# A change to a kernel

A Trainium2 kernel in raw Bass. Each change is traced through the code before it is run; then its result is given, and at the end why.

## The inputs

From the reference program:

~~~python
D_MODEL = 1024
BATCH = 1
SEQ = 256
DEPTH = 1
MIX_WIDTH = 256
CONV_K = 3
GMLP_GROUPS = 4
GMLP_CHUNK = 128
HEAD_DIM = 64
SB_HEADS = MIX_WIDTH // HEAD_DIM
FOX_HEADS = MIX_WIDTH // HEAD_DIM
Q_BLOCK = 128
N_BRANCH = 4
FFN_HIDDEN = -(-8 * D_MODEL // (3 * 256)) * 256
EPS = 1e-6
IN_SPLIT_SIZES = (MIX_WIDTH, MIX_WIDTH, MIX_WIDTH, 2 * MIX_WIDTH, MIX_WIDTH, MIX_WIDTH, MIX_WIDTH,
                  MIX_WIDTH, MIX_WIDTH, MIX_WIDTH, FOX_HEADS, N_BRANCH * D_MODEL)
N_IN = sum(IN_SPLIT_SIZES)
GRID_W = 64
CTX_LEN = 256
N_HEADS = 8
HEAD_DIM_2 = D_MODEL // 16
QK_W = N_HEADS * 2 * HEAD_DIM_2
V_W = N_HEADS * 2 * HEAD_DIM_2
ATTN_SCALE = HEAD_DIM_2 ** -0.5
ROT_FREQS = HEAD_DIM_2 // 4
ROPE_BASE = 10000.0
LAMBDA_STD = 0.1
F_GROUPS = 4
F_GROUP_DIM = D_MODEL // 8
F_W = F_GROUPS * F_GROUP_DIM
Q_OFF = 0
K_OFF = Q_OFF + QK_W
V_OFF = K_OFF + QK_W
F_OFF = V_OFF + V_W
GA_OFF = F_OFF + F_W
GF_OFF = GA_OFF + D_MODEL
PROJ_W = GF_OFF + D_MODEL
N_GROUPS = 4
def setup_inputs(seed=0):
    out = dict(first_inputs(seed))
    for name, value in second_inputs(seed + 1).items():
        if name != "x":
            out[name + "_2"] = value
    return out
def setup_inputs(seed=0):
    import zlib
    import numpy as np
    out = dict(_drawn_inputs(seed))
    spreads = {}
    factors = {'gmlp_ln_g': 5.027,
     'gmlp_ln_b': 8.0,
     'fox_q_norm_g': 7.164,
     'fox_k_norm_g': 6.886,
     'b_mod_2': 3.91,
     'norm1_g_2': 8.0,
     'norm2_g_2': 7.775,
     'lam_q1_2': 64.0,
     'lam_k1_2': 64.0,
     'lam_q2_2': 6.037,
     'lam_k2_2': 5.57,
     'subln_g_2': 8.0,
     'b_router_group_2': 8.0,
     'b_router_expert_2': 8.0,
     'final_g_2': 8.15}
    for name, (base, spread) in spreads.items():
        noise = np.random.default_rng([zlib.crc32(name.encode()), seed]).standard_normal(out[name].shape)
        drawn = base * np.exp(spread * noise) if base else spread * noise
        out[name] = __import__('jax').numpy.asarray(drawn.astype(out[name].dtype))
    for name, factor in factors.items():
        out[name] = (out[name] * factor).astype(out[name].dtype)
    return out
~~~

## The kernel

This version passes the check below. Parts that the changes do not touch are left out, as marked.

~~~python
from contextlib import ExitStack
import numpy as np
import concourse.bass as bass
from concourse import mybir
F32 = mybir.dt.float32
F32R = mybir.dt.float32r
ALU = mybir.AluOpType
ACT = mybir.ActivationFunctionType
AX = mybir.AxisListType
P = 128
D = 1024
SEQ = 256
KT = D // P
TT = SEQ // P
MIX = 256
# ... lines 16 to 19 left out
HD = 64
HEADS2 = 8
# ... lines 22 to 26 left out
EPS = 1e-6
NEG = -1e30
COL = 512
# ... lines 30 to 70 left out
    at, start = {}, 0
    for name, a in parts.items():
        at[name] = (start, a.shape[1])
        start += a.shape[1]
    return np.concatenate(list(parts.values()), 1).astype(np.float32), at
TABLES, TABLE_AT = shape_tables()
# ... lines 77 to 83 stand in the diff
    def cols(w, start, n=COL):
        return w[:, start:start + n].rearrange("(k p) n -> p k n", p=P)
    w_in, w_ffn, w_in2, w_mod = a["w_in"][0], a["w_ffn_in"][0], a["w_in_2"][0], a["w_mod_2"][0]
    out = [("in", cols(w_in, s, min(COL, GATE_RAW - s))) for s in W_IN_STARTS]
    out += [("gate", cols(w_in, GATE_RAW + COL * i)) for i in range(8)]
    wb = a["w_branch"][0].rearrange("n c d -> (n c) d")
    out += [("branch", cols(wb, COL * h)) for h in range(2)]
    out += [("out1", cols(a["w_out"][0], COL * h)) for h in range(2)]
    wo = a["w_ffn_out"][0]
    def ffn(kind, i):
# ... lines 94 to 96 left out
        return kind, cols(w_ffn, COL * i + (FFN if kind == "ffn_u" else 0), n)
    mod = [("mod_T", cols(w_mod, D * part + COL * h)) for part in (0, 1, 3, 4) for h in range(2)]
# ... lines 99 to 105 left out
    for name, start, n in (("q", Q_OFF, 2), ("k", K_OFF, 2), ("v", V_OFF, 2), ("f", F_OFF, 1), ("g2", GA_OFF, 4)):
        out += [(name, cols(w_in2, start + COL * i)) for i in range(n)]
    out.append(("fo", a["w_four_out_2"][0].rearrange("(k p) n -> p k n", p=P)))
    out.append(("mod_g1", cols(w_mod, 2 * D)))
    out += [("ao", cols(a["w_attn_out_2"][0], COL * h)) for h in range(2)]
    out.append(("mod_g1", cols(w_mod, 2 * D + COL)))
    out += [("out2", cols(a["w_out_2"][0], COL * h)) for h in range(2)]
    out += [("mod_g2", cols(w_mod, 5 * D + COL * h)) for h in range(2)]
    gate, up, down = (a[f"w_exp_{n}_2"][0] for n in ("gate", "up", "down"))
    out.append(("eg", cols(gate[0], 0)))
    for e in range(NEXP):
        out.append(("eu", cols(up[e], 0)))
        if e + 1 < NEXP:
            out.append(("eg", cols(gate[e + 1], 0)))
# ... lines 120 to 123 left out
    for c, (name, src) in enumerate(chunks):
# ... lines 125 to 149 left out
def block_pair_kernel(nc, a, out):
    chunks = plan_chunks(a)
    pieces, units, units_of = plan_units(chunks)
    index = {}
# ... lines 154 to 157 left out
    with ctx:
        def sb(name, shape, dt=F32):
            return ctx.enter_context(nc.sbuf_tensor(name, shape, dt))
        sems = {}
        def sem(name):
            if name not in sems:
                sems[name] = ctx.enter_context(nc.semaphore(name))
            return sems[name]
        ring = sb("ring", [P, RING * SLOT])
        tables = sb("tables_sb", [P, RESIDENT])
        x = sb("x_sb", [P, TT, D])
        w_hi = sb("w_hi", [P, UNITS * UNIT], F32R)
        w_lo = sb("w_lo", [P, UNITS * UNIT], F32R)
        acts = sb("acts", [P, 10240], F32R)
        arena = sb("arena", [P, 19456])
# ... lines 173 to 179 stand in the diff
        modT = sb("modT", [P, 4, KT, 2])
        silu_c = sb("silu_c", [P, KT, 2])
        crowded = sb("crowded", [1, 1], mybir.dt.int32)
        half_root = sb("half_root", [P, 16])
        st = sb("st", [P, 416])
        PG = ctx.enter_context(nc.psum_tensor("gemm_ps", [P, 4, 512], F32))
        PM = ctx.enter_context(nc.psum_tensor("mix_ps", [P, 4, 512], F32))
# ... lines 187 to 200 left out
        def feat(name, j=0):
            s, _ = ROWS[name]
            return feat_cols[:, s + j:s + j + 1]
# ... lines 204 to 212 left out
        FQK = at(10248, TT, 512)
# ... lines 214 to 223 left out
        TMP = at(14872, TT, COL)
# ... lines 225 to 230 left out
        V2 = at(6144, 4, D)
        SG2 = at(10240, TT, 2 * D)
        O = at(14336, TT, D)
        FN = at(14336, TT, COL)
        DT = at(15360, 2, 512)
        PP = at(16384, 2, 2, 512)
        RAW = at(16384, 2, 2, SEQ)
        ROT = at(17408, 2, 2, SEQ)
        AA = at(18432, 2, 512)
# ... lines 240 to 244 left out
        Y = at(2048, TT, D)
        XN3 = at(4096, TT, D)
        G2 = at(6144, D)
        JUNK3 = at(0, D)
        TF2 = at(8192, KT, SEQ)
# ... lines 250 to 267 left out
        four = acts[:, 8192:10240].rearrange("p (h k q) -> p h k q", h=2, k=4)
# ... lines 269 to 276 left out
        ds = st[:, 160:208]
# ... lines 278 to 295 left out
        def after(u, n=3):
            v = split_units[min(units[u]["split"] + n, len(split_units) - 1)]
            late = units_of[index["mod_g2"][0]][0]
            return min(v, late) if u < late else v
        def make_hi(act, u):
# ... lines 301 to 304 left out
            nc.scalar.activation(part(w_hi, u), raw_unit(u), ACT.Copy).then_inc(hi_made, 1)
# ... lines 306 to 309 left out
        step = {}
        n_steps = 0
        for name, n in (("in", 6), ("gate", 8), ("branch", 8), ("out1", 2), ("ffn", 20),
                        ("q", 2), ("k", 4), ("v", 4), ("f", 1), ("g2", 4),
# ... lines 314 to 322 left out
        made = [sem("pair0_made"), sem("pair1_made")]
        freed = [sem("pair0_freed"), sem("pair1_freed")]
        def pair_wait(eng, p, bank):
            eng.wait_ge(made[p % 2], 2 * (p // 2) + 1 + bank)
        def pair_free_wait(eng, p):
            if p >= 2:
# ... lines 329 to 334 stand in the diff
        NORM = {"x1": 0, "x2": 1, "ctx": 2, "x3": 3, "x4": 4, "last": 5}
        squares = sem("squares")
        SIDE = {}
        for g in range(GROUPS):
            e = PER_GROUP * g
            if g >= 1:
# ... lines 341 to 354 left out
        def last_product(i):
            def of_step(p):
                return made[p % 2], 2 * (p // 2) + 2
# ... lines 358 to 363 left out
            if name in ("eg", "eu"):
                p = step["exp"] + c
                return made[p % 2], 2 * (p // 2) + (1 if name == "eg" else 2)
            steps = {"branch": step["branch"] + 4 * c + 3, "k": step["k"] + 2 * c + 1, "v": step["v"] + 2 * c + 1,
                     "fo": step["y"] + 1, "ao": step["y"] + 3 + c,
# ... lines 369 to 379 left out
        def whole_chunk(half, k=KT):
# ... lines 381 to 383 left out
        def _(sp):
# ... lines 385 to 394 left out
            for i, q in enumerate(pieces):
# ... lines 396 to 401 left out
                src = chunks[q["chunk"]][1][:, q["k0"]:q["k0"] + q["ks"], :]
                sp.dma_start(raw(i), src).then_inc(landed[i % RING], 16)
# ... lines 404 to 415 left out
            for t in range(TT):
                sp.wait_ge(sem("out_ready"), t + 1)
                sp.dma_start(out[0, t * P:(t + 1) * P, :], XN3[:, t, :]).then_inc(sem("out_sent"), 16)
            sp.wait_ge(sem("out_sent"), 16 * TT)
        @block.gpsimd
        def _(pool):
            def load(dst, src, name, n=16):
                pool.dma_start(dst, src).then_inc(sem(name), n)
# ... lines 424 to 435 left out
            norm_roots("x1")
            load(lnw[:, 0, :], a["gmlp_ln_g"].partition_broadcast(P), "small")
            load(lnw[:, 1, :], a["gmlp_ln_b"].partition_broadcast(P), "small")
            load(qk_g[:, 0, :], a["fox_q_norm_g"].partition_broadcast(P), "small")
            load(qk_g[:, 1, :], a["fox_k_norm_g"].partition_broadcast(P), "small")
            for g in range(4):
# ... lines 442 to 448 stand in the diff
            load(rb[:, 4:20], a["b_router_expert_2"].partition_broadcast(P), "small2")
            at_unit = [0]
            def lo_up_to(u):
                while at_unit[0] <= u:
                    if units[at_unit[0]]["maker"] == "pool":
                        make_lo(pool, at_unit[0])
                    at_unit[0] += 1
            def end_of(name, c=-1):
                return units_of[index[name][c]][-1]
            lo_up_to(end_of("in", 2) + 3)
            root(gm[:, 2:4])
            lo_up_to(end_of("in", 4) + 3)
            root(fs[:, 40:56])
            lo_up_to(end_of("out1"))
            norm_roots("x2")
            pool.wait_ge(squares, 2 * NORM["x2"] + 2)
            load(CTX, a["ctx_2"][0].rearrange("(t p) d -> p t d", p=P), "ctx_in")
            norm_roots("ctx")
# ... lines 467 to 475 stand in the diff
            load(FINAL, a["final_g_2"].rearrange("(o n) -> o n", o=1).partition_broadcast(P), "late_in")
            load(wr[:, :, 0:4], a["w_router_group_2"][0].rearrange("(k p) n -> p k n", p=P), "late_in")
            load(wr[:, :, 4:20], a["w_router_expert_2"][0].rearrange("(k p) n -> p k n", p=P), "late_in")
            load(IOTA, a["tables"][:, RESIDENT:RESIDENT + WINDOWS * P], "late_in")
            lo_up_to(end_of("out2"))
            norm_roots("x4")
            lo_up_to(len(units) - 1)
            norm_roots("last")
        @block.tensor
        def _(pe):
# ... lines 486 to 488 left out
            def turn(name, src):
                j = TURN[name]
                pe.wait_ge(rows_ready, TT * (j + 1))
                for b in range(4):
                    for k in (2 * b, 2 * b + 1):
                        for t in range(TT):
                            last = nc.tensor.transpose(bank_of(j, k)[:, t * P:(t + 1) * P], src[:, t, k * P:(k + 1) * P], ident)
# ... lines 496 to 500 left out
            def product(c, outs, first=True, final=True, after_unit=()):
                for n, u in enumerate(units_of[c]):
                    product_unit(u, outs, first, final)
                    if n < len(after_unit):
                        after_unit[n]()
            def product_unit(u, outs, first, final):
                unit = units[u]
                if second_half and unit["k0"] + unit["ks"] > 4 and chunks[unit["chunk"]][0] != "fo":
                    pe.wait_ge(cols_dve, max(second_half))
                    second_half.clear()
                pe.wait_ge(hi_made, unit["split"] + 1)
                pe.wait_ge(lo_made[unit["maker"]], unit["lo"] + 1)
                hi, lo = part(w_hi, u), part(w_lo, u)
                at_end = u == units_of[unit["chunk"]][-1]
                for dst, kind, x_of, sel, opens, (s, n) in outs:
                    for j in range(unit["ks"]):
                        k = unit["k0"] + j
                        a_, b_ = first and k == 0 and opens, final and at_end and j == unit["ks"] - 1
                        xh, xl, wh, wl = x_of(0, k), x_of(1, k), hi[:, j, sel], lo[:, j, sel]
                        if kind == "rows":
                            mm(dst, xh, wh, start=a_, stop=False, skip_group_check=True)
                            mm(dst, xh, wl, start=False, stop=False, skip_group_check=True)
                            last = mm(dst, xl, wh, start=False, stop=b_, skip_group_check=True)
                        else:
                            mm(dst, wh, xh, start=a_, stop=False, skip_group_check=True)
                            mm(dst, wh, xl, start=False, stop=False, skip_group_check=True)
                            last = mm(dst, wl, xh, start=False, stop=b_, skip_group_check=True)
                    if at_end and n:
                        last.then_inc(s, n)
                if not at_end:
                    last.then_inc(sem("unit_used"), 1)
            def tokens(r, t, k0=0, src=None):
                v = place[:, r] if src is None else src
                return lambda h, k: v[:, h, k0 + k, t * P:(t + 1) * P]
            def rows(p, x_of, n=COL):
# ... lines 536 to 551 left out
            for c in range(2):
                pair_free_wait(pe, step["in"] + c)
# ... lines 554 to 561 left out
            pair_free_wait(pe, p)
            product(i + 2, half_rows(p, 0, halves[0]) + half_cols(p, 1, MIX))
            p = step["in"] + 3
            pair_free_wait(pe, p)
            product(i + 3, half_cols(p, 0, 0) + half_rows(p, 1, halves[1]))
            for c in (4, 5):
                pair_free_wait(pe, step["in"] + c)
# ... lines 569 to 643 left out
            for c in range(8):
                pair_free_wait(pe, step["gate"] + c)
# ... lines 646 to 649 left out
            for half in range(2):
                c = index["branch"][half]
                for u in units_of[c]:
# ... lines 653 to 655 left out
                    pair_free_wait(pe, p)
# ... lines 657 to 659 left out
                    for t in range(TT):
# ... lines 661 to 665 left out
                        last.then_inc(made[p % 2], 1)
            turn("merged", XN)
            cols_ready("merged")
            for half in range(2):
                pair_free_wait(pe, step["out1"] + half)
# ... lines 671 to 676 left out
            def modulation(c):
                p = mod_step(c)
                pair_free_wait(pe, p)
# ... lines 680 to 683 left out
                last.then_inc(made[p % 2], 2)
# ... lines 685 to 689 left out
            def up(chunk, p, r):
                pair_free_wait(pe, p)
# ... lines 692 to 710 left out
            for c in range(2):
                pair_free_wait(pe, step["q"] + c)
# ... lines 713 to 722 left out
            for c in range(2):
                p = step["k"] + 2 * c
                pair_free_wait(pe, p)
                pair_free_wait(pe, p + 1)
                product(index["k"][c], [(bank(p + m // 2, m % 2), "cols", lambda h, k: place[:, :, h, k, :],
                                         slice(m * P, (m + 1) * P), True, (made[(p + m // 2) % 2], 1)) for m in range(4)],
                        after_unit=pieces_between(2 + 2 * c))
            for c in range(2):
                p = step["v"] + 2 * c
                pair_free_wait(pe, p)
                pair_free_wait(pe, p + 1)
                product(index["v"][c], [(bank(p + t // 2, t % 2), "rows", tokens(t // 2, t % 2), slice(0, COL), True,
                                         (made[(p + t // 2) % 2], 1)) for t in range(4)],
                        after_unit=pieces_between(6) if c == 0 else ())
            pair_free_wait(pe, step["f"])
            product(index["f"][0], rows(step["f"], lambda t: tokens(1, t)))
# ... lines 739 to 752 left out
            def scores(n):
                hd, t = n // TT, n % TT
                if n >= 1:
                    pe.wait_ge(sem("probs"), 2 * n)
                for c in range(2):
                    last = mm(PM[:, c, :], QT[c * HD:(c + 1) * HD, hd, t * P:(t + 1) * P], KTT[c * HD:(c + 1) * HD, hd, :], start=True, stop=True)
                last.then_inc(sem("scores"), 1)
            def probs_turn(n):
                pe.wait_ge(sem("diff"), n + 1)
                if n >= 1:
                    pe.wait_ge(sem("diff_T"), n)
                for k in range(4):
                    last = nc.tensor.transpose(PM[:, 2, k * P:(k + 1) * P], PP[:, n % 2, 0, k * P:(k + 1) * P], ident)
                last.then_inc(sem("diff_turned"), 1)
# ... lines 767 to 777 stand in the diff
            for n in range(N + 2):
                if n < N:
                    c, q = n // 4, n % 4
                    p = step["g2"] + c
                    if q == 0:
# ... lines 783 to 788 stand in the diff
                    heads_out(n - 2)
            def mod_rows(name, which, c, k0=0, k1=KT):
                p = step["y"] + 2 + 3 * c if name == "mod_g1" else step[name] + c
                if k0 == 0:
                    pair_free_wait(pe, p)
                w = whole(index[name][c])
                for k in range(k0, k1):
                    mm(bank(p, 0), SB[:, k, :], w(k), start=(k == 0), stop=False)
# ... lines 797 to 807 stand in the diff
            cols_ready("heads")
            for half in range(2):
                pair_free_wait(pe, step["y"] + 3 + half)
                product(index["ao"][half], rows(step["y"] + 3 + half, lambda t: tokens(0, t)))
            mod_rows("mod_g1", 0, 1, 0, KT // 2)
            turn("y2", Y)
            mod_rows("mod_g1", 0, 1, KT // 2, KT)
            cols_ready("y2")
            for half in range(2):
                pair_free_wait(pe, step["out2"] + half)
                product(index["out2"][half], rows(step["out2"] + half, lambda t: tokens(1, t)))
            mod_rows("mod_g2", 1, 0)
            turn("x4", XN3)
            cols_ready("x4")
            pe.wait_ge(cols_act, TURN["x4"] + 1)
            for t in range(TT):
                for k in range(KT):
                    last = mm(PM[:, 0, t * 20:(t + 1) * 20], TF2[:, k, t * P:(t + 1) * P], wr[:, k, :], start=(k == 0), stop=(k == KT - 1))
# ... lines 826 to 871 left out
            pair_free_wait(pe, step["exp"])
# ... lines 873 to 879 left out
            for e in range(NEXP):
# ... lines 881 to 883 left out
                if e + 1 < NEXP:
                    if (e + 1) % PER_GROUP == 0:
                        pe.wait_ge(sem("xs_ready"), 2 * ((e + 1) // PER_GROUP + 1))
                    pair_free_wait(pe, p + 1)
# ... lines 888 to 913 left out
            with pe.If(again == 1):
                for p in (step["exp"] + NEXP - 2, step["exp"] + NEXP - 1):
                    pe.wait_ge(freed[p % 2], 2 * (p // 2 + 1))
# ... lines 917 to 947 left out
        def _(act):
            A = nc.scalar.activation
            chain = [0]
            def link(ins):
                chain[0] += 1
                ins.then_inc(sem("act_chain"), 1)
                act.wait_ge(sem("act_chain"), chain[0])
            at_unit = [0]
            def hi_up_to(u):
                while at_unit[0] <= min(u, len(units) - 1):
                    if units[at_unit[0]]["maker"]:
                        make_hi(act, at_unit[0])
                    at_unit[0] += 1
            def hi_for(name, c=-1):
                hi_up_to(after(units_of[index[name][c]][-1]))
            def take(p, b, out, fn=ACT.Copy, src=None, **kw):
                pair_wait(act, p, b)
                A(out, bank(p, b) if src is None else src, fn, **kw).then_inc(freed[p % 2], 1)
            def norm_squares(name, src, junk):
                j = NORM[name]
                for t in range(TT):
                    A(junk, src[:, t, :], ACT.Square, accum_out=ss[:, 2 * j + t:2 * j + t + 1]).then_inc(squares, 1)
                    act.wait_ge(squares, 2 * j + t + 1)
            def cols(name, r, full, scale=None, shift=None):
                j = TURN[name]
                for k in range(4, KT):
                    if k % 2 == 0:
                        act.wait_ge(turned, 4 * j + k // 2 + 1)
                    src = PM[:, k // 2, (k % 2) * SEQ:(k % 2 + 1) * SEQ]
                    kw = {}
                    fn = ACT.Copy
                    if scale is not None:
                        kw["scale"] = scale(k)
                    if shift is not None:
                        kw["bias"] = shift(k)
                        fn = ACT.Identity
                    link(A(full[:, k, :], src, fn, **kw))
                if r is None:
                    act.nop().then_inc(cols_act, 1)
                else:
                    A(place[:, r, 0, 4:KT, :], full[:, 4:KT, :], ACT.Copy).then_inc(cols_act, 1)
# ... lines 989 to 1001 left out
            A(U, bank(p + 1, 1), ACT.Gelu_apprx_tanh).then_inc(freed[(p + 1) % 2], 1)
# ... lines 1003 to 1006 left out
            act.nop().then_inc(freed[(p + 2) % 2], 1)
            pair_wait(act, p + 2, 1)
            A(SQ, bank(p + 2, 1), ACT.Copy).then_inc(sem("stick_qk"), 1)
            act.wait_ge(sem("stick_qk"), 1)
            act.nop().then_inc(freed[(p + 2) % 2], 1)
            hi_for("in", 3)
            pair_wait(act, p + 3, 0)
            A(SK, bank(p + 3, 0), ACT.Copy).then_inc(sem("stick_qk"), 1)
            act.wait_ge(sem("stick_qk"), 2)
            act.nop().then_inc(freed[(p + 3) % 2], 1)
            pair_wait(act, p + 3, 1)
            A(SV, bank(p + 3, 1), ACT.Copy).then_inc(sem("stick_v"), 1)
            act.wait_ge(sem("stick_v"), 1)
            act.nop().then_inc(freed[(p + 3) % 2], 1)
# ... lines 1021 to 1024 left out
            for t in range(TT):
                pair_wait(act, p + 5, t)
                link(A(FV[:, t, :], bank(p + 5, t)[:, 0:MIX], ACT.Copy))
                A(FR[:, t, :], bank(p + 5, t)[:, MIX:MIX + 4], ACT.Copy).then_inc(freed[(p + 5) % 2], 1)
# ... lines 1029 to 1033 left out
            def fox_T():
                act.wait_ge(sem("fox_turned"), 1)
                link(A(FT[:, 0:2, :], PM[:, 0, :], ACT.Copy))
                A(FT[:, 2:4, :], PM[:, 1, :], ACT.Copy).then_inc(sem("fox_T"), 1)
# ... lines 1038 to 1062 left out
            A(silu_c[:, :, 1], feats("c_ctx_2", 0, 8), ACT.Silu).then_inc(sem("silu_c"), 1)
# ... lines 1064 to 1069 left out
            for c in range(6):
# ... lines 1071 to 1077 left out
                for b in range(2 if c < FFN_GROUPS - 1 else 1):
# ... lines 1079 to 1081 left out
                    act.nop().then_inc(freed[p % 2], 1 if c < FFN_GROUPS - 1 else 2)
            hi_for("ffn_o")
            act.wait_ge(sem("lam_sums"), 2)
            A(ds[:, 2:4], ds[:, 0:2], ACT.Exp).then_inc(sem("lam_exp"), 1)
# ... lines 1086 to 1091 left out
            for j in range(4):
# ... lines 1093 to 1097 left out
                A(RAW[:, j % 2, :, :], bank(p, j % 2), ACT.Copy).then_inc(sem("rope_raw"), 1)
                act.wait_ge(sem("rope_raw"), j + 1)
                act.nop().then_inc(freed[p % 2], 1)
            for j in range(4):
# ... lines 1102 to 1104 left out
                for b in range(2):
                    pair_wait(act, p, b)
                    link(A(KTT[:, 2 * j + b, 0:SEQ], bank(p, b)[:, 0:SEQ], ACT.Copy))
                    ins = A(RAW[:, j % 2, b, :], bank(p, b)[:, SEQ:512], ACT.Copy)
# ... lines 1109 to 1113 left out
                    act.nop().then_inc(freed[p % 2], 1)
            for j in range(4):
                p = step["v"] + j
                hi_for("v", j // 2)
                for b in range(2):
                    pair_wait(act, p, b)
                    c = j // 2
                    A(V2[:, 2 * (j % 2) + b, c * COL:(c + 1) * COL], bank(p, b), ACT.Copy).then_inc(sem("v_copied"), 1)
                    act.wait_ge(sem("v_copied"), 2 * j + b + 1)
                    act.nop().then_inc(freed[p % 2], 1)
# ... lines 1124 to 1126 left out
            for t in range(TT):
                pair_wait(act, p, t)
                A(FN[:, t, :], bank(p, t), ACT.Copy).then_inc(sem("four_rows"), 1)
                act.wait_ge(sem("four_rows"), t + 1)
                act.nop().then_inc(freed[p % 2], 1)
            for g in range(4):
                act.wait_ge(sem("four_1"), g + 1)
                if g >= 2:
# ... lines 1135 to 1142 stand in the diff
                for c in range(2):
                    A(PP[:, n % 2, c, :], PM[:, c, :], ACT.Exp, scale=HD ** -0.5, bias=ds[:, 16 + 2 * (n % 2) + c:17 + 2 * (n % 2) + c],
                      accum_out=ds[:, 20 + 2 * (n % 2) + c:21 + 2 * (n % 2) + c]).then_inc(sem("probs"), 1)
# ... lines 1146 to 1161 stand in the diff
                A(G1[:, c * COL:(c + 1) * COL], bank(p, 0), ACT.Copy).then_inc(sem("g1_rows"), 1)
# ... lines 1163 to 1171 stand in the diff
                p = step["mod_g2"] + c
                pair_wait(act, p, 1)
                A(G2[:, c * COL:(c + 1) * COL], bank(p, 0), ACT.Copy).then_inc(sem("g2_rows"), 1)
                act.wait_ge(sem("g2_rows"), c + 1)
                act.nop().then_inc(freed[p % 2], 2)
            act.wait_ge(sem("x_3"), 4)
            norm_squares("x4", x, JUNK4)
            second_gate(0)
            cols("x4", None, TF2, scale=lambda k: modT[:, 3, k, 0:1], shift=lambda k: modT[:, 2, k, 0:1])
            hi_up_to(units_of[index["eg"][0]][-1])
            def side(job):
# ... lines 1183 to 1192 left out
                for i in range(4):
                    k = 4 * half + i
                    ins = A(XF[:, k, :], PM[:, 3, i * P:(i + 1) * P], ACT.Identity, scale=modT[:, 3, k, 0:1], bias=modT[:, 2, k, 0:1])
# ... lines 1196 to 1199 left out
                A(win_T[:, g % 2, 0, 4 * half:4 * half + 4, :], XF[:, 4 * half:4 * half + 4, :], ACT.Copy).then_inc(sem("xs_hi"), 1)
# ... lines 1201 to 1211 left out
            for e in range(NEXP):
# ... lines 1213 to 1218 left out
                act.nop().then_inc(freed[p % 2], 1)
# ... lines 1220 to 1226 left out
                A(hs[:, e % 2, 0, :, :], PM[:, 2, :].rearrange("p (k q) -> p k q", k=4), ACT.Copy).then_inc(sem("hidden_hi"), 1)
# ... lines 1228 to 1241 left out
        def _(dve):
            V_ = nc.vector
            chain = [0]
            def link(ins):
                chain[0] += 1
                ins.then_inc(sem("vec_chain"), 1)
                dve.wait_ge(sem("vec_chain"), chain[0])
            roots = [0]
            def inv_sqrt(ins):
                roots[0] += 1
                ins.then_inc(sem("var_ready"), 1)
                dve.wait_ge(sem("root_ready"), roots[0])
            def norm_rows(name, src, dst, g_turn):
                j = NORM[name]
                for t in range(TT):
# ... lines 1257 to 1260 left out
                    if g_turn:
                        ins.then_inc(rows_ready, 1)
# ... lines 1263 to 1265 left out
            def lo_up_to(u):
                while at_unit[0] <= min(u, len(units) - 1):
                    if units[at_unit[0]]["maker"] == "dve":
                        make_lo(dve, at_unit[0])
                    at_unit[0] += 1
            def lo_for(name, c=-1):
                lo_up_to(after(units_of[index[name][c]][-1]))
            def split(dst_hi, dst_lo, src, last_sem):
                link(V_.tensor_copy(dst_hi, src))
                V_.tensor_tensor(dst_lo, src, dst_hi, ALU.subtract).then_inc(sem(last_sem), 1)
            def cols(name, r, full, scale=None, shift=None):
                j = TURN[name]
                for k in range(4):
                    if k % 2 == 0:
                        dve.wait_ge(turned, 4 * j + k // 2 + 1)
                    src = PM[:, k // 2, (k % 2) * SEQ:(k % 2 + 1) * SEQ]
                    if scale is None:
                        ins = V_.tensor_copy(full[:, k, :], src)
                    elif shift is None:
                        ins = V_.tensor_scalar(full[:, k, :], src, scale(k), None, ALU.mult)
                    else:
                        ins = V_.tensor_scalar(full[:, k, :], src, scale(k), shift(k), ALU.mult, ALU.add)
                if r is None:
                    ins.then_inc(cols_dve, 2)
                    return
                link(ins)
                link(V_.tensor_copy(place[:, r, 0, 0:4, :], full[:, 0:4, :]))
                V_.tensor_tensor(place[:, r, 1, 0:4, :], full[:, 0:4, :], place[:, r, 0, 0:4, :], ALU.subtract).then_inc(cols_dve, 1)
                dve.wait_ge(cols_act, j + 1)
                V_.tensor_tensor(place[:, r, 1, 4:KT, :], full[:, 4:KT, :], place[:, r, 0, 4:KT, :], ALU.subtract).then_inc(cols_dve, 1)
            def modulation(c):
# ... lines 1297 to 1301 left out
                V_.tensor_tensor(dst, bank(p, 0)[:, 0:8].rearrange("p (m c) -> p m c", c=2),
                                 feats("b_mod_2", b0, 4).unsqueeze(2).to_broadcast([P, 4, 2]), ALU.add).then_inc(freed[p % 2], 2)
                dve.wait_ge(freed[p % 2], 2 * (p // 2 + 1))
                if c in (3, 7):
                    g = "norm1_g_2" if c == 3 else "norm2_g_2"
                    V_.scalar_tensor_tensor(modT[:, part, :, :], modT[:, part, :, :], 1.0,
                                            feats(g, 0, 8).unsqueeze(2).to_broadcast([P, KT, 2]), ALU.add, ALU.mult).then_inc(sem("mod_cols"), 1)
# ... lines 1309 to 1323 left out
            dve.wait_ge(freed[p % 2], 2)
            V_.tensor_tensor(XC[:, :, 2:SEQ + 2], CC, bank(p + 1, 0).rearrange("p (j q) -> p j q", j=2), ALU.mult).then_inc(freed[(p + 1) % 2], 1)
            dve.wait_ge(freed[(p + 1) % 2], 2)
            for j in range(2):
                y = CC[:, j, :]
                link(V_.tensor_scalar(y, XC[:, j, 0:SEQ], feat("w_conv", j), None, ALU.mult))
                link(V_.scalar_tensor_tensor(y, XC[:, j, 1:SEQ + 1], feat("w_conv", 2 + j), y, ALU.mult, ALU.add))
                link(V_.scalar_tensor_tensor(y, XC[:, j, 2:SEQ + 2], feat("w_conv", 4 + j), y, ALU.mult, ALU.add))
# ... lines 1332 to 1340 left out
            sq = TMP[:, :, 0:MIX]
# ... lines 1342 to 1346 left out
            V_.tensor_tensor(V, V, lnw[:, 1, :].unsqueeze(1).to_broadcast([P, TT, MIX]), ALU.add).then_inc(sem("spatial_v"), 1)
            dve.wait_ge(freed[(p + 4) % 2], 2 * ((p + 4) // 2 + 1))
            nh = 2 * HEADS1
            heads = FQK.rearrange("p t (h d) -> p t h d", d=HD)
# ... lines 1351 to 1357 left out
            for n in range(2):
                hv = heads[:, :, n * HEADS1:(n + 1) * HEADS1, :]
                for t in range(TT):
                    ins = V_.tensor_tensor(hv[:, t], hv[:, t], qk_g[:, n, :].unsqueeze(1).to_broadcast([P, HEADS1, HD]), ALU.mult)
# ... lines 1362 to 1365 left out
            dve.wait_ge(freed[(p + 5) % 2], 2 * ((p + 5) // 2 + 1))
            V_.tensor_tensor(FR, FR, bf[:, :].unsqueeze(1).to_broadcast([P, TT, HEADS1]), ALU.add).then_inc(sem("fox_abs"), 1)
# ... lines 1368 to 1376 left out
            V_.tensor_tensor(T3, T3, tab("strict").unsqueeze(1).to_broadcast([P, 4, 384]), ALU.mult).then_inc(sem("stick_l"), 1)
# ... lines 1378 to 1380 left out
            V_.tensor_copy(NLF.rearrange("p t h n -> p (t h) n"), fs[:, 0:8].unsqueeze(2).to_broadcast([P, 8, P])).then_inc(sem("fox_f"), 1)
# ... lines 1382 to 1384 left out
            dve.wait_ge(freed[(p + 1) % 2], 2)
# ... lines 1386 to 1388 left out
            for j in range(2):
                ins = V_.tensor_tensor(y4[:, j], m4[:, j], bs[:, j, :].unsqueeze(1).to_broadcast([P, TT, P]), ALU.add)
# ... lines 1391 to 1414 left out
            V_.tensor_tensor(T2[:, :, P:384], T2[:, :, P:384], fs[:, 36:40].unsqueeze(2).to_broadcast([P, 4, 2 * P]), ALU.mult).then_inc(sem("fox_p"), 1)
# ... lines 1416 to 1419 left out
            for half in range(2):
                for n in range(4):
                    p = step["branch"] + 4 * half + n
                    for t in range(TT):
                        pair_wait(dve, p, t)
                        if (half, n, t) == (0, 0, 0):
                            dve.wait_ge(freed[(step["gate"] + 7) % 2], 2 * ((step["gate"] + 7) // 2 + 1))
                            dve.wait_ge(freed[(step["gate"] + 6) % 2], 2 * ((step["gate"] + 6) // 2 + 1))
                        g = sg(2 * n + half, t)
                        m = XN[:, t, half * COL:(half + 1) * COL]
                        if n == 0:
                            V_.tensor_tensor(m, g, bank(p, t), ALU.mult).then_inc(freed[p % 2], 1)
                        else:
                            tmp = TMP[:, t, :]
                            V_.tensor_tensor(tmp, g, bank(p, t), ALU.mult).then_inc(freed[p % 2], 1)
                            dve.wait_ge(freed[p % 2], 2 * (p // 2) + t + 1)
                            ins = V_.tensor_tensor(m, m, tmp, ALU.add)
                            if half == 1 and n == 3:
                                ins.then_inc(rows_ready, 1)
                            else:
                                link(ins)
            cols("merged", 0, TF)
            for half in range(2):
                p = step["out1"] + half
                for t in range(TT):
# ... lines 1445 to 1448 left out
                    V_.nop().then_inc(freed[p % 2], 1)
# ... lines 1450 to 1453 left out
            cols("x2", 1, TF, scale=lambda k: feat("norm_ffn_g", k))
            def first_gather():
                lo_up_to(units_of[index["eg"][0]][-1])
# ... lines 1457 to 1460 left out
            def hidden(p, buf, dst, tiles, done):
                for b in range(tiles // 2):
                    pair_wait(dve, p, b)
                    V_.tensor_tensor(buf[:, 2 * b:2 * b + 2, :], buf[:, 2 * b:2 * b + 2, :],
                                     bank(p, b).rearrange("p (j q) -> p j q", j=2), ALU.mult).then_inc(freed[p % 2], 1 if tiles == 4 else 2)
                dve.wait_ge(freed[p % 2], 2 * (p // 2 + 1))
                split(dst[:, 0, 0:tiles, :], dst[:, 1, 0:tiles, :], buf[:, 0:tiles, :], done)
            for c in range(FFN_GROUPS):
# ... lines 1469 to 1471 left out
                    dve.wait_ge(sem("ffn_made"), c - 1)
                if c >= 1:
                    modulation(c + 1)
                hidden(up_step(c), SILU[:, c % 2], hidden_at(0)[:, c % 2],
                       4 if c < FFN_GROUPS - 1 else 2, "ffn_hidden")
                if c == 3:
# ... lines 1478 to 1484 stand in the diff
            dve.wait_ge(sem("lam_exp"), 1)
# ... lines 1486 to 1492 stand in the diff
                    xs = x[:, t, half * COL:(half + 1) * COL]
                    V_.tensor_tensor(xs, xs, PM[:, 2 * t + half, :], ALU.add).then_inc(sem("x_2"), 1)
            modulation(7)
            dve.wait_ge(sem("x_2"), 4)
            norm_rows("x3", x, X3_ROWS, True)
            dve.wait_ge(sem("mod_cols"), 2)
            cols("ctx", 0, TF, scale=lambda k: modT[:, 1, k, 1:2], shift=lambda k: modT[:, 0, k, 1:2])
            cols("x3", 1, TF, scale=lambda k: modT[:, 1, k, 0:1], shift=lambda k: modT[:, 0, k, 0:1])
            for j in range(8):
# ... lines 1502 to 1505 left out
                link(V_.tensor_tensor(rot, PM[:, j % 2, :].rearrange("p (a q) -> p a q", a=2),
                                      tab("sin").unsqueeze(1).to_broadcast([P, 2, SEQ]), ALU.mult))
                link(V_.tensor_tensor(dst, raw, tab("cos").unsqueeze(1).to_broadcast([P, 2, SEQ]), ALU.mult))
# ... lines 1509 to 1511 left out
            for g in range(4):
                dve.wait_ge(sem("four_2"), g + 1)
                split(four[:, 0, g, :], four[:, 1, g, :], PM[:, 2 + g % 2, 0:SEQ], "four_B")
            N = HEADS2 * TT
            for n in range(N):
                nm = ds[:, 16 + 2 * (n % 2):18 + 2 * (n % 2)]
                sums = ds[:, 20 + 2 * (n % 2):22 + 2 * (n % 2)]
                dve.wait_ge(sem("scores"), n + 1)
                link(V_.tensor_reduce(ds[:, 8:10], PM[:, 0:2, :], AX.X, ALU.max))
                V_.tensor_scalar(nm, ds[:, 8:10], -HD ** -0.5, None, ALU.mult).then_inc(sem("nmax"), 1)
                if n >= 1:
                    dve.wait_ge(sem("diff_turned"), n)
                    if n >= 3:
                        dve.wait_ge(sem("heads_made"), n - 2)
# ... lines 1526 to 1556 stand in the diff
                    pair_wait(dve, p, t)
# ... lines 1558 to 1571 stand in the diff
                for t in range(TT):
                    pair_wait(dve, p, t)
                    xs = x[:, t, half * COL:(half + 1) * COL]
                    tmp = XN3[:, t, half * COL:(half + 1) * COL]
                    V_.tensor_tensor(tmp, G1[:, half * COL:(half + 1) * COL], bank(p, t), ALU.mult).then_inc(freed[p % 2], 1)
                    dve.wait_ge(freed[p % 2], 2 * (p // 2) + t + 1)
                    V_.tensor_tensor(xs, xs, tmp, ALU.add).then_inc(sem("x_3"), 1)
                    dve.wait_ge(sem("x_3"), 2 * half + t + 1)
            norm_rows("x4", x, XN3, True)
            cols("x4", None, TF2, scale=lambda k: modT[:, 3, k, 0:1], shift=lambda k: modT[:, 2, k, 0:1])
            dve.wait_ge(sem("logits"), 1)
            L = ms[:, 0:40].rearrange("p (t n) -> p t n", t=TT)
            V_.tensor_tensor(L, PM[:, 0, 0:40].rearrange("p (t n) -> p t n", t=TT), rb[:, :].unsqueeze(1).to_broadcast([P, TT, 20]),
# ... lines 1585 to 1587 left out
            rev = tab("rev").unsqueeze(1).to_broadcast([P, TT, 4])
            def small(s, n):
                return ms[:, s:s + TT * n].rearrange("p (t n) -> p t n", t=TT) if n > 1 else ms[:, s:s + TT]
            def spread(v, n=4):
                return v.unsqueeze(2).to_broadcast([P, TT, n])
            def first_max(src, top, hot, tmp):
                link(V_.tensor_reduce(top, src, AX.X, ALU.max))
                link(V_.tensor_tensor(hot, src, spread(top), ALU.is_equal))
                link(V_.tensor_tensor(hot, hot, rev, ALU.mult))
                link(V_.tensor_reduce(tmp, hot, AX.X, ALU.max))
                link(V_.tensor_tensor(hot, hot, spread(tmp), ALU.is_equal))
# ... lines 1599 to 1605 left out
            link(V_.tensor_reduce(first, rank, AX.X, ALU.add))
# ... lines 1607 to 1678 left out
            def add_expert(acc_rows, e, window, waits, done):
                gate = SLOT_GATES[:, window, e:e + 1]
                for half in range(2):
# ... lines 1682 to 1685 left out
                    else:
                        ins = V_.scalar_tensor_tensor(acc, PM[:, half, :], gate, acc, ALU.mult, ALU.add)
# ... lines 1688 to 1693 left out
            for e in range(NEXP):
# ... lines 1695 to 1702 left out
                V_.nop().then_inc(freed[p % 2], 1)
# ... lines 1704 to 1761 left out
            for t in range(TT):
                V_.tensor_tensor(XN3[:, t, :], XN3[:, t, :], FINAL, ALU.mult).then_inc(sem("out_ready"), 1)
# ... lines 1764 to 1781 left out
~~~

## The check

Each version is built for the chip and then run in the instruction-level simulator with its race detector on. The run must end, and the outputs must be finite and agree with the reference within bounds. A version can fail by a data race, a semaphore race, a deadlock, NaN or inf, wrong values, a read of memory that it has not written, or a refusal by the build. The simulator fills memory that was never written with NaN and refuses most reads of bytes that still belong to an earlier tile.

## Change 1, to the kernel above

~~~diff
--- before.py
+++ after.py
@@ -77,7 +77,7 @@
 RESIDENT = TABLE_AT["slots"][0]
 ROWS = {}
 for _name, _n in (("norm_mix_g", 8), ("norm_ffn_g", 8), ("norm1_g_2", 8), ("norm2_g_2", 8), ("c_2", 8),
-                  ("c_ctx_2", 8), ("b_mod_2", 48), ("w_conv", 6)):
+                  ("c_ctx_2", 8), ("b_mod_2", 48), ("w_conv", 6), ("subln_g_2", 1)):
     ROWS[_name] = (sum(n for _, n in ROWS.values()), _n)
 N_ROWS = sum(n for _, n in ROWS.values())
 def plan_chunks(a):
@@ -173,7 +173,7 @@
         feat_cols = sb("feat_cols", [P, N_ROWS])
         lnw = sb("lnw", [P, 2, MIX])
         qk_g = sb("qk_g", [P, 2, HD])
-        subln = sb("subln", [P, P])
+        junk_head = sb("junk_head", [P, P])
         bs = sb("bs", [P, 2, P])
         bf = sb("bf", [P, HEADS1])
         rb = sb("rb", [P, 20])
@@ -329,6 +329,8 @@
                 eng.wait_ge(freed[p % 2], 2 * (p // 2))
         def bank(p, b):
             return PG[:, 2 * (p % 2) + b, :]
+        def head_slot(n):
+            return PM[:, 3, n % 4 * P:(n % 4 + 1) * P]
         TURN = {"x1": 0, "merged": 1, "x2": 2, "ctx": 3, "x3": 4, "heads": 5, "y2": 6, "x4": 7}
         rows_ready, turned = sem("rows_ready"), sem("turned")
         cols_dve, cols_act = sem("cols_by_vector"), sem("cols_by_scalar")
@@ -442,7 +444,6 @@
                 h = 64 * (g % 2)
                 load(bs[h:h + 64, g // 2, :], a["b_spatial"][0, g:g + 1, :].partition_broadcast(64), "small")
             load(bf[:, :], a["fox_forget_b"].partition_broadcast(P), "small")
-            load(subln[:, :], a["subln_g_2"].partition_broadcast(P), "small2")
             for j, n in enumerate(("lam_q1_2", "lam_k1_2", "lam_q2_2", "lam_k2_2")):
                 load(lamv[:, j, :], a[n].partition_broadcast(P), "small2")
             load(rb[:, 0:4], a["b_router_group_2"].partition_broadcast(P), "small2")
@@ -467,9 +468,8 @@
             lo_up_to(units_of[index["q"][0]][-1])
             norm_roots("x3")
             lo_up_to(end_of("g2"))
-            lo_up_to(units_of[index["fo"][0]][1])
+            lo_up_to(end_of("fo"))
             root(ds[:, 32:48])
-            lo_up_to(units_of[index["fo"][0]][-1])
             pool.wait_ge(sem("heads_rows"), HEADS2 * TT)
             load(BM[0:1, 0, :], a["b_mod_2"][:, 2 * D:3 * D], "late_in")
             load(BM[0:1, 1, :], a["b_mod_2"][:, 5 * D:6 * D], "late_in")
@@ -767,11 +767,17 @@
             def heads_out(n):
                 hd, t = n // TT, n % TT
                 pe.wait_ge(sem("diff_T"), n + 1)
-                if n >= 1:
-                    pe.wait_ge(sem("heads_rows"), n)
+                if n >= 4:
+                    pe.wait_ge(sem("heads_rows"), n - 3)
+                    pe.wait_ge(sem("heads_squares"), n - 3)
                 for k in range(4):
-                    last = mm(PM[:, 3, 0:P], AA[:, n % 2, k * P:(k + 1) * P], V2[:, k, hd * P:(hd + 1) * P], start=(k == 0), stop=(k == 3))
+                    last = mm(head_slot(n), AA[:, n % 2, k * P:(k + 1) * P], V2[:, k, hd * P:(hd + 1) * P], start=(k == 0), stop=(k == 3))
                 last.then_inc(sem("heads_made"), 1)
+            y0 = step["y"]
+            fo_outs = [(bank(y0 + half, t), "rows", tokens(None, t, src=four), slice(half * COL, (half + 1) * COL), True,
+                        (made[(y0 + half) % 2], 1)) for half in range(2) for t in range(TT)]
+            def fo_unit(i):
+                product_unit(units_of[index["fo"][0]][i], fo_outs, True, True)
             pe.wait_ge(sem("four_B"), 4)
             pe.wait_ge(sem("kv_ready"), 8)
             N = HEADS2 * TT
@@ -783,6 +789,13 @@
                         pair_free_wait(pe, p)
                     product_unit(units_of[index["g2"][c]][q], rows(p, lambda t: tokens(1, t)), True, True)
                     scores(n)
+                elif n == N:
+                    pair_free_wait(pe, y0)
+                    pair_free_wait(pe, y0 + 1)
+                    fo_unit(0)
+                    fo_unit(1)
+                else:
+                    fo_unit(2)
                 if 1 <= n <= N:
                     probs_turn(n - 1)
                 if n >= 2:
@@ -797,11 +810,7 @@
                 if k1 == KT:
                     pe.wait_ge(sem("late_in"), 96)
                     mm(bank(p, 0), ones[0:1, :], BM[0:1, which, c * COL:(c + 1) * COL], start=False, stop=True).then_inc(made[p % 2], 2)
-            p = step["y"]
-            pair_free_wait(pe, p)
-            pair_free_wait(pe, p + 1)
-            product(index["fo"][0], [(bank(p + half, t), "rows", tokens(None, t, src=four), slice(half * COL, (half + 1) * COL), True,
-                                      (made[(p + half) % 2], 1)) for half in range(2) for t in range(TT)])
+            fo_unit(3)
             pe.wait_ge(sem("sb_ready"), 1)
             mod_rows("mod_g1", 0, 0)
             turn("heads", O)
@@ -1135,8 +1144,18 @@
                     act.wait_ge(sem("four_2"), g - 1)
                 A(DT[:, g % 2, :], PM[:, g % 2, :], ACT.Copy).then_inc(sem("four_A"), 1)
             N = HEADS2 * TT
+            def head_rows(m):
+                hd, t = m // TT, m % TT
+                act.wait_ge(sem("heads_made"), m + 1)
+                A(O[:, t, hd * P:(hd + 1) * P], head_slot(m), ACT.Copy).then_inc(sem("heads_rows"), 1)
+                if m >= 1:
+                    act.wait_ge(sem("heads_squares"), m)
+                A(junk_head[:, :], head_slot(m), ACT.Square,
+                  accum_out=ds[:, 32 + t * HEADS2 + hd:33 + t * HEADS2 + hd]).then_inc(sem("heads_squares"), 1)
             for n in range(N):
                 hi_up_to(after(units_of[index["g2"][n // 4]][n % 4]))
+                if n >= 3:
+                    head_rows(n - 3)
                 act.wait_ge(sem("nmax"), n + 1)
                 if n >= 2:
                     act.wait_ge(sem("diff_turned"), n - 1)
@@ -1146,16 +1165,10 @@
                 if n % 4 == 3:
                     c = n // 4
                     for t in range(TT):
-                        take(step["g2"] + c, t, SG2[:, t, c * COL:(c + 1) * COL], ACT.Sigmoid)
-                if n >= 1:
-                    act.wait_ge(sem("heads_made"), n)
-                    m = n - 1
-                    A(O[:, m % TT, (m // TT) * P:(m // TT + 1) * P], PM[:, 3, 0:P], ACT.Copy).then_inc(sem("heads_rows"), 1)
-            act.wait_ge(sem("heads_made"), N)
-            m = N - 1
-            A(O[:, m % TT, (m // TT) * P:(m // TT + 1) * P], PM[:, 3, 0:P], ACT.Copy).then_inc(sem("heads_rows"), 1)
+                        take(step["g2"] + c, t, SG2[:, t, c * COL:(c + 1) * COL], ACT.Tanh, scale=0.5)
             hi_for("fo")
-            act.wait_ge(sem("heads_rows"), N)
+            for m in range(N - 3, N):
+                head_rows(m)
             def first_gate(c):
                 p = step["y"] + 2 + 3 * c
                 pair_wait(act, p, 1)
@@ -1163,9 +1176,9 @@
                 act.wait_ge(sem("g1_rows"), c + 1)
                 act.nop().then_inc(freed[p % 2], 2)
             first_gate(0)
-            cols("heads", 0, TF2)
+            cols("heads", 0, TF2, scale=lambda k: feat("subln_g_2"))
             hi_for("ao", 1)
-            cols("y2", 1, TF2)
+            cols("y2", 1, TF2, scale=lambda k: 0.5)
             first_gate(1)
             hi_for("out2", 1)
             def second_gate(c):
@@ -1478,7 +1491,7 @@
                     dve.wait_ge(sem("ctx_in"), 16)
                     norm_rows("ctx", CTX, XN2, True)
             lo_for("ffn_o")
-            dve.wait_ge(sem("small2"), 16 * 7)
+            dve.wait_ge(sem("small2"), 16 * 6)
             for j in range(2):
                 link(V_.tensor_tensor(lamv[:, 2 * j, :], lamv[:, 2 * j, :], lamv[:, 2 * j + 1, :], ALU.mult))
                 V_.tensor_reduce(ds[:, j:j + 1], lamv[:, 2 * j, :], AX.X, ALU.add).then_inc(sem("lam_sums"), 1)
@@ -1486,7 +1499,7 @@
             link(V_.tensor_tensor(ds[:, 4:5], ds[:, 2:3], ds[:, 3:4], ALU.subtract))
             lam = ds[:, 5:6]
             link(V_.tensor_scalar(lam, ds[:, 4:5], 0.2, None, ALU.add))
-            link(V_.tensor_scalar(subln[:, :], subln[:, :], 0.8, None, ALU.mult))
+            link(V_.tensor_scalar(feat("subln_g_2"), feat("subln_g_2"), 0.8, None, ALU.mult))
             dve.wait_ge(sem("ffn_made"), FFN_GROUPS)
             for t in range(TT):
                 for half in range(2):
@@ -1526,31 +1539,27 @@
                     V_.tensor_copy(AA[:, (n - 1) % 2, :], PM[:, 2, :]).then_inc(sem("diff_T"), 1)
                 dve.wait_ge(sem("probs"), 2 * n + 2)
                 link(V_.reciprocal(ds[:, 12:14], sums))
-                link(V_.tensor_tensor(ds[:, 14:15], ds[:, 13:14], lam, ALU.mult))
-                link(V_.tensor_scalar(PP[:, n % 2, 1, :], PP[:, n % 2, 1, :], ds[:, 14:15], None, ALU.mult))
+                link(V_.tensor_scalar(PP[:, n % 2, 1, :], PP[:, n % 2, 1, :], ds[:, 13:14], lam, ALU.mult, ALU.mult))
                 V_.scalar_tensor_tensor(PP[:, n % 2, 0, :], PP[:, n % 2, 0, :], ds[:, 12:13], PP[:, n % 2, 1, :],
                                         ALU.mult, ALU.subtract).then_inc(sem("diff"), 1)
             dve.wait_ge(sem("diff_turned"), N)
             V_.tensor_copy(AA[:, (N - 1) % 2, :], PM[:, 2, :]).then_inc(sem("diff_T"), 1)
             V_.tensor_copy(SB, silu_c[:, :, 0:1].to_broadcast([P, KT, P])).then_inc(sem("sb_ready"), 1)
+            dve.wait_ge(sem("heads_squares"), N)
+            r = ds[:, 32:48]
+            inv_sqrt(V_.tensor_scalar(r, r, 1.0 / P, EPS, ALU.mult, ALU.add))
             dve.wait_ge(sem("heads_rows"), N)
-            hv = O.rearrange("p t (h d) -> p (t h) d", d=P)
-            sq = XN3.rearrange("p t (h d) -> p (t h) d", d=P)
-            r = ds[:, 32:48]
-            link(V_.tensor_tensor(sq, hv, hv, ALU.mult))
-            link(V_.tensor_reduce(r, sq, AX.X, ALU.add))
-            inv_sqrt(V_.tensor_scalar(r, r, 1.0 / P, EPS, ALU.mult, ALU.add))
-            link(V_.tensor_tensor(hv, hv, r.unsqueeze(2).to_broadcast([P, 16, P]), ALU.mult))
             for t in range(TT):
                 ht = O[:, t, :].rearrange("p (h d) -> p h d", d=P)
-                V_.tensor_tensor(ht, ht, subln[:, :].unsqueeze(1).to_broadcast([P, HEADS2, P]), ALU.mult).then_inc(rows_ready, 1)
+                rt = r[:, t * HEADS2:(t + 1) * HEADS2]
+                V_.tensor_tensor(ht, ht, rt.unsqueeze(2).to_broadcast([P, HEADS2, P]), ALU.mult).then_inc(rows_ready, 1)
             for half in range(2):
                 p = step["y"] + half
                 for t in range(TT):
                     pair_wait(dve, p, t)
                     g = SG2[:, t, D + half * COL:D + (half + 1) * COL]
-                    V_.tensor_tensor(Y[:, t, half * COL:(half + 1) * COL], g, bank(p, t), ALU.mult).then_inc(freed[p % 2], 1)
-            cols("heads", 0, TF2)
+                    V_.scalar_tensor_tensor(Y[:, t, half * COL:(half + 1) * COL], g, 1.0, bank(p, t), ALU.add, ALU.mult).then_inc(freed[p % 2], 1)
+            cols("heads", 0, TF2, scale=lambda k: feat("subln_g_2"))
             for half in range(2):
                 p = step["y"] + 3 + half
                 for t in range(TT):
@@ -1558,14 +1567,14 @@
                     g = SG2[:, t, half * COL:(half + 1) * COL]
                     tmp = XN3[:, t, 0:COL]
                     ys = Y[:, t, half * COL:(half + 1) * COL]
-                    V_.tensor_tensor(tmp, g, bank(p, t), ALU.mult).then_inc(freed[p % 2], 1)
+                    V_.scalar_tensor_tensor(tmp, g, 1.0, bank(p, t), ALU.add, ALU.mult).then_inc(freed[p % 2], 1)
                     dve.wait_ge(freed[p % 2], 2 * (p // 2) + t + 1)
                     ins = V_.tensor_tensor(ys, ys, tmp, ALU.add)
                     if half == 1:
                         ins.then_inc(rows_ready, 1)
                     else:
                         link(ins)
-            cols("y2", 1, TF2)
+            cols("y2", 1, TF2, scale=lambda k: 0.5)
             dve.wait_ge(sem("g1_rows"), 2)
             for half in range(2):
                 p = step["out2"] + half
~~~

### Trace

1. Hunks in order.
- `ROWS` gains `("subln_g_2", 1)`; `feat_cols` grows one column.
- `subln` becomes `junk_head` [P, P].
- `head_slot(n)` is 128 columns of PSUM bank `PM[:, 3]`, slot `n % 4`.
- Pool: the `subln` load on `small2` goes; `lo_up_to(end_of("fo"))` precedes `root(ds[:, 32:48])`.
- PE `heads_out`: waits become `heads_rows >= n - 3` and `heads_squares >= n - 3` for n >= 4; output goes to `head_slot(n)`. `fo_unit(0..2)` move into trips N and N+1, `fo_unit(3)` follows the loop.
- ACT: `head_rows(m)` copies and squares `head_slot(m)`, called as `head_rows(n - 3)`; Sigmoid becomes Tanh with scale 0.5; the tail calls m = 13, 14, 15 after `hi_for("fo")`; `act.wait_ge(sem("heads_rows"), N)` goes; `cols` get scales.
- DVE: `small2` wait 7 to 6 loads; 0.8 applied to `feat("subln_g_2")`; `lam` product fused; square and reduce removed; gates become `(g + 1) * bank`; `cols` get scales.

2. Bank `PM[:, 3]`, old ordering. All writes went to `PM[:, 3, 0:P]`, and `heads_out(n)` waited `heads_rows >= n`, so every earlier ACT read of the bank had completed before the next matmul group. The copy of m waited `heads_made >= m + 1`, and `heads_out(m + 1)` waited for that copy. PE and ACT strictly alternated on the bank.

3. New geometry. `PM` is [P, 4, 512] fp32, so `PM[:, 3, :]` is 2048 bytes per partition, one bank. Slots 0 to 3 are bytes 0-511, 512-1023, 1024-1535, 1536-2047 of that bank, each on all 128 partitions, so all four quadrants.

4. PE trips, N = 16. Trip n runs `scores(n)`, `probs_turn(n - 1)`, `heads_out(n - 2)`.
- Trip 2: `heads_out(0)`, slot 0, waits `diff_T >= 1`.
- Trip 3: `heads_out(1)`, slot 1, waits `diff_T >= 2` only.
- Trip 6: `heads_out(4)`, slot 0, waits `heads_rows >= 1`, `heads_squares >= 1`.
- Trip 11: `heads_out(9)`, slot 1, waits both >= 6, which covers `head_rows(5)`.
- Trip 17: `heads_out(15)`, slot 3, waits both >= 12, which covers `head_rows(11)`.
The same bytes are therefore never overwritten before their reader completes: slot reuse at distance 4 is closed by the two waits.

5. ACT trips. Trip 3 runs `head_rows(0)` first: `act.wait_ge(sem("heads_made"), 1)`, then Copy and Square out of slot 0. Then `nmax >= 4` and the two Exp that lift `probs` to 8.

6. Is `heads_out(1)`, which writes slot 1, ordered against `head_rows(0)`, which reads slot 0 of the same bank?
- Read before write: the PE waits issued before `heads_out(1)` are `probs >= 6` in `scores(3)`, `diff >= 3` and `diff_T >= 2` in `probs_turn(2)`, and `diff_T >= 2` again. `probs` reaches 6 in ACT trip 2. `diff` reaches 3 in DVE trip 2 after `probs >= 6`. None of these passes through ACT trip 3, where `head_rows(0)` stands.
- Write before read: `head_rows(0)` waits only `heads_made >= 1`. Earlier ACT waits (`nmax >= 3`, `diff_turned >= 1` in trip 2) come from PE trips 1 and 2. `heads_made >= 2` is never awaited before the read.
Neither direction has an edge. The Trainium skill, page "PSUM — Partial Sum Buffer", states that a TensorE write and a ScalarE read on one bank and quadrant at once raise a collision error even when the columns are disjoint, and that guarding is to go by bank and quadrant rather than by address. This is an unordered pair on one bank.

7. The pattern repeats. `head_rows(m)` sits in ACT trip m + 3 and `heads_out(m + 1)` in PE trip m + 3, whose waits reach ACT only up to trip m + 2 and `head_rows(m - 3)`. `heads_out(m + 2)` follows `scores(m + 4)`, which waits `probs >= 2m + 8`, raised by Exp instructions queued behind `head_rows(m)`, so that pair does have a semaphore path. The open pair occurs for every m from 0 to 12 and for m = 14; in the tail `head_rows(13)` is also unordered against `heads_out(15)`.

8. Written-bits. `start=(k == 0)` clears the bits of the whole bank but no data. Each group's four matmuls are issued back to back and no other group in bank 3 is open, so finished slots keep their values. The `fo` groups use four separate `PG` banks, apart from `PM`.

9. Deadlock. `head_rows(n - 3)` needs `heads_made >= n - 2`, from PE trip n - 1, whose waits reach ACT trip n - 2; satisfied. PE trip 16 waits `pair_free_wait` on y0 and y0 + 1, freed by the `take` calls of the `g2` steps, the last in ACT trip 15, which needs only PE trip 15. `fo_unit` needs `hi_made`: trip 15 of ACT runs `hi_up_to(after(...))` three splits ahead, and `hi_for("fo")` now precedes the tail `head_rows`. Its own waits are in `make_hi` and `make_lo`, which are left out. Pool makes all `fo` low parts before `root`, which removes a dependence on `var_ready` rather than adding one. No cycle shows in the printed lines.

10. Sums of squares. Column `32 + t * 8 + hd` covers 32 to 47 once each, and DVE slices `r[:, t * 8:(t + 1) * 8]` in the same order after `heads_squares >= 16`. `junk_head` rewrites are chained by `heads_squares >= m`. The writes to `O` overlay `FN` and `DT` at the same point or later than before. The removed `heads_rows >= N` wait on ACT is replaced in effect by DVE's wait ahead of `rows_ready`.

11. Counts and values. `small2` loads printed: four `lamv` plus two `rb` = 6, matching `16 * 6`. sigmoid(x) = 0.5 * (tanh(x/2) + 1); both gate uses add 1.0, and `cols("y2")` scales by 0.5 on both engines. After the turn of `O`, partition p of block k is channel p of head k, so the per-partition `feat("subln_g_2")` is the right factor. The loader of `feat_cols` is left out. ACT's read of the scaled column follows `turned`, which follows DVE's later `rows_ready`. The fused `tensor_scalar` has two fp32 pointer scalars, which is legal.

12. Weighing. Counts, indices and values agree, and no printed line makes a cycle or an illegal operand. The lack of order in step 6 holds on every schedule and is met first at trip 3: ACT's Copy and Square from slot 0 against PE's matmuls into slot 1 of `PM[:, 3]`. The forecast is a data race in the form of a PSUM bank conflict.

Verdict before the run: it fails with a data race (chance of passing: 22 in 100).

### Result

The version failed with a data race.

~~~text
PsumBankConflict: PSUM bank conflict (core 0): PE WRITE(mix_ps) and the earlier Activation READ(mix_ps) both use PSUM bank 7, partitions 0-31, and nothing orders them: the earlier instruction is Activation instruction #314 and engine PE is only synchronized with Activation instructions through #311.
Prior Instruction I-9325 : ACT Activation out=[dt.float32@junk_head_set:[[128, 128], [1, 128]], dt.float32@st_set+192:[[416, 128], [1, 1]]] in=[dt.float32@mix_ps_set+1536:[[2048, 128], [1, 128]], 0, 1, 0] func=ActivationFunctionType.Square  update:S[heads_squares]++1
Current Instruction I-5235 :  PE Matmult wait:S[diff_T]>=2 out=[dt.float32@mix_ps_set+1664:[[2048, 128], [1, 128]]] in=[dt.float32@arena_set+6144:[[19456, 128], [1, 128]], dt.float32@arena_set+18944:[[19456, 128], [1, 128]]] start_tensor_calc=True stop_tensor_calc=False tile_size=(128, 128) tile_position=(0, 0) 
~~~

## Trying a fix

Step 6 found it: the prior read (mix_ps+1536, junk_head) is `head_rows(0)`'s Square, the current write (mix_ps+1664, `diff_T` >= 2) is `heads_out(1)`. Activation #314 exceeds PE's known #311. `heads_out(n)` must await both reads of all earlier heads, whatever their slot.

~~~diff
--- before.py
+++ after.py
@@ -768,7 +768,7 @@
                 hd, t = n // TT, n % TT
                 pe.wait_ge(sem("diff_T"), n + 1)
-                if n >= 4:
-                    pe.wait_ge(sem("heads_rows"), n - 3)
-                    pe.wait_ge(sem("heads_squares"), n - 3)
+                if n >= 1:
+                    pe.wait_ge(sem("heads_rows"), n)
+                    pe.wait_ge(sem("heads_squares"), n)
                 for k in range(4):
                     last = mm(head_slot(n), AA[:, n % 2, k * P:(k + 1) * P], V2[:, k, hd * P:(hd + 1) * P], start=(k == 0), stop=(k == 3))
@@ -1167,7 +1167,7 @@
                     for t in range(TT):
                         take(step["g2"] + c, t, SG2[:, t, c * COL:(c + 1) * COL], ACT.Tanh, scale=0.5)
-            hi_for("fo")
             for m in range(N - 3, N):
                 head_rows(m)
+            hi_for("fo")
             def first_gate(c):
                 p = step["y"] + 2 + 3 * c
~~~

Both reads of head m now precede `heads_out(m + 1)`, and `heads_made` orders the reverse side. In trips, `head_rows(m)` needs only PE trip m + 2. The tail reads move before `hi_for("fo")`, whose look-ahead likely waits on `fo` units used after `heads_out(14)`. Trip 15 already looks ahead three splits, to `fo_unit(2)`. The main risk is a deadlock or a second fault in the left-out makers or `feat_cols` loader; passing looks more likely. Chance of passing: 82 in 100.

The patched version passed the check.

The run confirms that the two waits order the bank and that the program ends with right values; it was not run on a chip. The patch cures the fault. It gives up the overlap of `heads_out` with ScalarE's reads of earlier heads, so the four slots no longer allow any; TensorE's work on other banks may still overlap those reads. "needs only PE trip m + 2" is too strong: ScalarE runs `hi_up_to` first. The move of `hi_for("fo")` guesses at left-out waits, and no run tested it alone.

## Why change 1 failed

The Trainium skill, page "PSUM — Partial Sum Buffer", gives the rule: TensorE and ScalarE must be ordered on one bank and quadrant even at disjoint columns. An overlap on a chip raises a collision error and the reader mostly gets wrong data, so the harm is real. Before the change, `pe.wait_ge(sem("heads_rows"), n)` for `n >= 1` protected these lines.

The trace in hindsight. Step 6 decided it: it listed the PE waits ahead of `heads_out(1)`, found none passing through ScalarE's trip 3, and named the pair that the message reports. Its list of waits is incomplete: `product_unit` in PE trip 3 also waits on `hi_made` and `lo_made`, and the message shows that these do not reach past #311 either. Step 5 is off in one word, as `hi_up_to` runs ahead of `head_rows(0)` in ScalarE's trip 3. Step 7's path through `scores(m + 4)` exists only up to m = 11; for m = 12 there is no `scores(16)`, and the order comes from `diff >= 16` in `probs_turn(15)`, which follows `probs >= 32`. None of these changes the forecast.

Step 9 rested on `make_hi` and `make_lo`, which are left out. The failing run stopped at the conflict, and the patched version puts the last three `head_rows` calls ahead of `hi_for("fo")`, so the change's own tail order was never run to the end. Step 11 rested on the left-out loader of `feat_cols`; the patched version keeps those lines and the scales, so its agreement with the reference settles the values in the simulator.

To carry over. When a PSUM output is rotated over column slots so that a wait between TensorE and its reader can be relaxed, check whether the slots lie in one 2 KiB bank on the same 32-partition quadrant; if they do, each matmul group must still be ordered against every ScalarE or VectorE read of that bank, not only against the reader of its own slot.
